# A change to a kernel

A Trainium2 kernel in raw Bass for eight cores. Each change is traced through the code before it is run; then its result is given, and at the end why.

## The inputs

From the reference program:

~~~python
D_MODEL = 1024
BATCH = 1
SEQ = 512
DEPTH = 2
N_HEADS = 16
D_NOPE = 64
D_V = 64
D_CQ = 256
D_CKV = 128
IDX_HEADS = 8
IDX_DIM = 64
TOPK_MAX = 256
Q_BLOCK = 128
W_IN_COLS = D_CQ + D_CKV + IDX_DIM + IDX_HEADS
CONV_WIDTH = 31
D_FF = 4 * D_MODEL
NUM_BUCKETS = 32
MAX_EXACT = 16
MAX_DISTANCE = 128
EPS = 1e-6
N_ATTN_LAYERS = (DEPTH + 1) // 2
N_CONV_LAYERS = DEPTH // 2
kernel_name = "dsa_conformer_interleaved_hybrid"
_drawn_inputs = setup_inputs
def setup_inputs(seed: int = 0) -> dict:
    key = jax.random.key(seed)
    ks = iter(jax.random.split(key, 32))
    nrm = lambda shape, scale: jax.random.normal(next(ks), shape, jnp.float32) * scale
    gain = lambda shape: 1.0 + 0.05 * jax.random.normal(next(ks), shape, jnp.float32)
    nA, nB, D = N_ATTN_LAYERS, N_CONV_LAYERS, D_MODEL
    return {
        "x": nrm((BATCH, SEQ, D), 1.0),
        "norm_mix": gain((DEPTH, D)),
        "norm_mlp": gain((DEPTH, D)),
        "norm_final": gain((D,)),
        "rel_bias": nrm((NUM_BUCKETS, N_HEADS), 0.5),
        "attn_w_in": nrm((nA, D, W_IN_COLS), D ** -0.5),
        "attn_q_norm": gain((nA, D_CQ)),
        "attn_kv_norm": gain((nA, D_CKV)),
        "attn_kidx_norm": gain((nA, IDX_DIM)),
        "attn_w_qidx": nrm((nA, D_CQ, IDX_HEADS * IDX_DIM), D_CQ ** -0.5),
        "attn_w_uq": nrm((nA, D_CQ, N_HEADS * D_NOPE), D_CQ ** -0.5),
        "attn_w_uk": nrm((nA, D_CKV, N_HEADS, D_NOPE), D_CKV ** -0.5),
        "attn_w_uv": nrm((nA, D_CKV, N_HEADS, D_V), D_CKV ** -0.5),
        "attn_w_o": nrm((nA, N_HEADS * D_V, D), (N_HEADS * D_V) ** -0.5),
        "conv_w_pw1": nrm((nB, D, 2 * D), D ** -0.5),
        "conv_b_pw1": nrm((nB, 2 * D), 0.02),
        "conv_w_dw": nrm((nB, CONV_WIDTH, D), CONV_WIDTH ** -0.5),
        "conv_b_dw": nrm((nB, D), 0.02),
        "conv_ln_g": gain((nB, D)),
        "conv_ln_b": nrm((nB, D), 0.02),
        "conv_w_pw2": nrm((nB, D, D), D ** -0.5),
        "conv_b_pw2": nrm((nB, D), 0.02),
        "mlp_w_up": nrm((DEPTH, D, D_FF), D ** -0.5),
        "mlp_w_down": nrm((DEPTH, D_FF, D), D_FF ** -0.5),
    }
def setup_inputs(seed=0):
    import zlib
    import numpy as np
    out = dict(_drawn_inputs(seed))
    spreads = {}
    factors = {'attn_kv_norm': 3.133,
     'conv_b_pw1': 6.557,
     'conv_b_dw': 3.889,
     'conv_ln_b': 7.811,
     'conv_b_pw2': 4.455,
     'conv_ln_g': 3.833}
    for name, (base, spread) in spreads.items():
        noise = np.random.default_rng([zlib.crc32(name.encode()), seed]).standard_normal(out[name].shape)
        drawn = base * np.exp(spread * noise) if base else spread * noise
        out[name] = __import__('jax').numpy.asarray(drawn.astype(out[name].dtype))
    for name, factor in factors.items():
        out[name] = (out[name] * factor).astype(out[name].dtype)
    return out
~~~

## The kernel

This version passes the check below. Parts that the changes do not touch are left out, as marked.

~~~python
from contextlib import ExitStack
import concourse.bass as bass
from concourse import mybir
from concourse.alu_op_type import AluOpType as ALU
F32 = mybir.dt.float32
ACT = mybir.ActivationFunctionType
AXIS = mybir.AxisListType
CORES = 8
P = 128
SEQ, D, D_FF = 512, 1024, 4096
KT = D // P
HEADS, D_HEAD = 16, 64
# ... lines 13 to 17 left out
NB, MAX_DISTANCE = 32, 128
TAPS = 31
EPS = 1e-6
MASKED, NOT_YET, TAKEN = -1e30, -3e38, -3.4e38
OWN = SEQ // CORES
HALO = 32
ROWS = OWN + HALO
# ... lines 25 to 32 left out
GROUPS = D_FF // FF
C_WO, C_MLP0 = 0, 4
C_PW1 = C_MLP0 + 8 * GROUPS
# ... lines 36 to 38 left out
RING, EARLY = 18, 10
def mlp_chunk(layer, kind, j):
    first = (C_MLP0, C_MLP1)[layer]
    if kind == "up":
        return first + (4 * j if j < 2 else 8 * j - 8)
# ... lines 44 to 64 stand in the diff
    with ctx:
        def sb(name, shape, dt=F32):
            return ctx.enter_context(nc.sbuf_tensor(name, shape, dt))
        def sem(name):
            return ctx.enter_context(nc.semaphore(name))
        ring = sb("ring", [P, RING, CHUNK])
        attn_b = sb("attn_b", [P, 4096])
        sa = sb("sa", [P, 4096])
        sc = sb("sc", [P, 5120])
        x = sb("x", [ROWS, D])
# ... lines 75 to 81 stand in the diff
        attn_a = ring[:, EARLY:RING, :].rearrange("p c n -> p (c n)")
        band = tiles(attn_a[0:ROWS, 0:HEADS * BAND], BAND)
        ckv = tiles(attn_a[:, 3584:4096], P)
        lg = tiles(attn_a[0:ROWS, 4096:4096 + HEADS * SEQ], SEQ)
        val = tiles(attn_a[:, 12288:16384], HEADS * D_HEAD)
# ... lines 87 to 92 left out
        cq, kid, kidT = sa[0:ROWS, 1344:1600], tiles(sa[:, 1600:2112], P), sa[:, 2112:2624]
        relu_s = tiles(sa[0:ROWS, 2624:3648], SEQ)
        score = sc[0:ROWS, 0:512]
        pT, oT, o = tiles(sc[:, 1536:2304], KB * ROWS), tiles(sc[:, 3840:4608], ROWS), tiles(sc[0:ROWS, 512:768], P)
        caus = sc[0:ROWS, 4608:5120]
# ... lines 98 to 115 stand in the diff
        y = sc[0:OWN, 3584:4608]
        v5, ms9, v10, r10 = small[:, 0:5], small[:, 5:14], small[:, 14:24], small[:, 24:34]
        sso = small[0:ROWS, 34:35]
        wsc = small[0:ROWS, 40:48]
        m8 = small[0:ROWS, 48:56]
# ... lines 121 to 127 stand in the diff
        (vec_in, own_in, xo_in, rel_in, caus_in, wq_in, wu_in, rev_out, band_in, bias_in, out_done, const_rdy,
         win_rdy, sqk_rdy, ssum_add, ss_mm, rev_mm, rev_rdy, kv_mm, own_mm, stat_rdy, own_stat, ckv_rdy,
# ... lines 130 to 138 stand in the diff
                "kv_mm", "own_mm", "stat_rdy", "own_stat", "ckv_rdy", "kid_rdy", "cq_rdy", "kT_mm", "kT_rdy",
                "cqT_mm", "cqT_rdy", "qi_mm", "qi_rdy", "qh_mm", "qh_rdy", "sc_mm", "sc_relu", "sc_acc", "taken",
# ... lines 141 to 150 stand in the diff
            return vec[:, v + k:v + k + 1]
        def at(c):
            return ring[:, c % RING, :]
        def chunk_wait(engine, c):
            engine.wait_ge(ring_in[c % RING], 16 * (c // RING + 1))
        def product_wait(engine, layer, kind, j):
# ... lines 157 to 168 stand in the diff
            elif c >= EARLY + 6:
                sp.wait_ge(pv_mm, HEADS)
            elif c >= EARLY + 2:
                sp.wait_ge(pt_mm, 4 * (c - EARLY - 1))
            elif c >= EARLY:
                sp.wait_ge(kT_mm, 2)
                sp.wait_ge(bias_added, HEADS)
        block = ctx.enter_context(nc.Block())
        @block.sync
        def _(sp):
            sp.dma_start(vec[:, :], vectors).then_inc(vec_in, 16)
            for i, (first, end) in enumerate(X_PARTS):
                sp.dma_start(xkT[:, first:end, :], keys_t[:, first:end, :]).then_inc(x_in[i], 16)
                sp.dma_start(win[:, first:end, :], w_in[:, first:end, :]).then_inc(x_in[i], 16)
                if i == 1:
                    sp.dma_start(xoT[:, :, :], own_t).then_inc(own_in, 16)
            sp.dma_start(x[:, :], own_x).then_inc(xo_in, 16)
            sp.dma_start(wqidx[:, :, :], w_qidx).then_inc(wq_in, 16)
            sp.dma_start(wuq[:, :, :], w_uq).then_inc(wu_in, 16)
            sp.dma_start(caus, causal).then_inc(caus_in, 16)
            sp.dma_start(wuk[:, :, :], w_uk).then_inc(wu_in, 16)
            sp.dma_start(wuv, w_uv).then_inc(wu_in, 16)
            sp.wait_ge(rev_rdy, 1)
            sp.dma_start(rev_dram.ap(), revs).then_inc(rev_out, 16)
            sp.wait_ge(rev_out, 16)
            skewed = bass.AP(tensor=rev_dram, offset=0, ap=[[1, ROWS], [REV, HEADS], [1, BAND]])
            sp.dma_start(band[:, :, :], skewed).then_inc(band_in, 16)
            for c in range(CHUNKS):
                slot_free(sp, c)
# ... lines 198 to 204 stand in the diff
            sp.dma_start(out, y).then_inc(out_done, 16)
            sp.wait_ge(out_done, 16)
        @block.gpsimd
        def _(pool):
            pool.memset(ident[:, :], 0.0).then_inc(const_rdy, 1)
            pool.memset(ones[:, :], 1.0).then_inc(const_rdy, 1)
            pool.wait_ge(const_rdy, 2)
            pool.affine_select(out=ident[:, :], in_=ident[:, :], compare_op=ALU.not_equal, fill=1.0, base=0,
                               pattern=[[-1, P]], channel_multiplier=1).then_inc(const_rdy, 1)
            for k in range(KT):
                pool.wait_ge(sqk_rdy, k + 1)
                if k == 0:
                    pool.tensor_scalar(ssum, sqk[:, 0, :], 1.0, 1.0, ALU.mult, ALU.mult).then_inc(ssum_add, 1)
                else:
                    pool.wait_ge(ssum_add, k)
                    pool.tensor_tensor(ssum, ssum, sqk[:, k % 2, :], ALU.add).then_inc(ssum_add, 1)
            pool.wait_ge(band_in, 16)
# ... lines 222 to 236 stand in the diff
            def square_root(dst, src):
                roots[0] += 1
                act.wait_ge(inv_rdy, roots[0])
                act.activation(dst, src, ACT.Sqrt).then_inc(root_rdy, 1)
            act.dma_start(relb, rel_bias).then_inc(rel_in, 16)
            act.dma_start(onehot, buckets).then_inc(rel_in, 16)
            def load_table(function):
                tables[0] += 1
                act.activation(small[:, 231:232], ones[:, 0:1], function).then_inc(table_rdy, 1)
                act.wait_ge(table_rdy, tables[0])
            tables = [0]
            act.wait_ge(const_rdy, 2)
            load_table(ACT.Sqrt)
            for k in range(KT):
# ... lines 251 to 253 left out
                act.activation(sqk[:, k % 2, :], xkT[:, k, :], ACT.Square, scale=D ** -0.5).then_inc(sqk_rdy, 1)
            act.wait_ge(xo_in, 16)
            act.activation(junk[0:ROWS, :], x[:, :], ACT.Square, scale=D ** -0.5, accum_out=sso).then_inc(own_stat, 1)
# ... lines 257 to 263 left out
            act.wait_ge(ones_rdy, 2)
# ... lines 265 to 268 left out
            for b in range(KB):
                act.activation(ckv[:, b, :], ps[:, b, 0:D_CKV], ACT.Copy, scale=r10[:, b:b + 1]).then_inc(ckv_rdy, 1)
            act.wait_ge(kT_mm, 1)
            act.activation(ckvT, ps[:, 6, :], ACT.Copy, scale=col(V_KVN)).then_inc(kT_rdy, 1)
            act.wait_ge(qi_mm, 1)
            act.activation(qiT.rearrange("p k n -> p (k n)"), ps[:, 4, 0:4 * ROWS], ACT.Copy).then_inc(qi_rdy, 1)
            def queries(n):
                act.wait_ge(qh_mm, n + 1)
                act.activation(qhT[:, 4 * n:4 * n + 4, :].rearrange("p k n -> p (k n)"), ps[:, 1 + n, 0:4 * ROWS], ACT.Copy,
                               scale=D_HEAD ** -0.5).then_inc(qh_rdy, 1)
# ... lines 279 to 303 left out
            for t in range(HEADS + 5):
# ... lines 305 to 309 left out
                if 0 <= h < HEADS:
# ... lines 311 to 313 left out
                    act.activation(pT[:, h % 2, :], ps[:, h % 2, 0:KB * ROWS], ACT.Copy).then_inc(pt_rdy, 1)
                if t % 2 == 0 and t >= 6:
                    pair = (t - 6) // 2
                    act.wait_ge(ot_mm, pair + 1)
                    act.activation(oT[:, pair, :], ps[:, 4 + pair % 2, 0:ROWS], ACT.Copy).then_inc(ot_rdy, 1)
            def norm_stat(n, rows):
                act.wait_ge(x_rdy, 2 * n + 2)
                act.activation(squares[0:rows, :] if n else junk[0:rows, :], x[0:rows, :], ACT.Square, scale=D ** -0.5,
                               accum_out=ms[n][0:rows, :]).then_inc(ss_rdy, 1)
            def mlp(layer):
# ... lines 324 to 343 left out
                take_hidden(0)
                for j in range(GROUPS):
                    if j + 2 < GROUPS:
                        take_rows(j + 2)
                    if j + 1 < GROUPS:
# ... lines 349 to 389 stand in the diff
                act.activation(dsq[:, t], dev[:, t], ACT.Square, scale=D ** -0.5).then_inc(dsq_rdy, 1)
            load_table(ACT.Sqrt)
            square_root(root, inv)
            load_table(ACT.Silu)
            for k in range(KT):
                t = slice(OWN * k, OWN * k + OWN)
                act.wait_ge(z_rdy, k // HALF + 1)
                act.activation(sz[:, t], z[:, t], ACT.Silu, scale=col(V_LNG, k), bias=col(V_LNB, k)).then_inc(silu_rdy, 1)
# ... lines 398 to 406 left out
            act.wait_ge(rr_rdy, 4)
            act.activation(y[:, 512:1024], y[:, 512:1024], ACT.Copy, scale=rr[3][0:OWN, :]).then_inc(y_rdy, 1)
        @block.vector
        def _(dve):
            links = [0]
            def link(ins):
                links[0] += 1
                ins.then_inc(chain, 1)
                dve.wait_ge(chain, links[0])
# ... lines 416 to 424 left out
            def row_inverse_root(dst, mean_square, rows):
                v = v10[0:rows, 0:1]
                link(dve.tensor_scalar(v, mean_square, EPS, None, ALU.add))
                return inverse_root(dst, v, inv10[0:rows, 0:1], root10[0:rows, 0:1], step10[0:rows, 0:1])
# ... lines 429 to 434 stand in the diff
                dve.tensor_scalar(win[:, k, :], win[:, k, :], col(V_MIX0, k), None, ALU.mult).then_inc(win_rdy, 1)
            dve.wait_ge(own_stat, 1)
            dve.wait_ge(ones_rdy, 3)
            dve.tensor_scalar(v10[0:ROWS, 9:10], sso, EPS, None, ALU.add)
# ... lines 439 to 450 left out
            for ins in own_scaled:
                ins.then_inc(cq_rdy, 1)
# ... lines 453 to 455 left out
            for n in range(2):
                dve.tensor_scalar(cqT[:, n, :], ps[:, 5, 128 * n:128 * n + ROWS], col(V_QN, n), None, ALU.mult).then_inc(
                    cqT_rdy, 1)
            for b in range(KB):
                dve.wait_ge(ckv_rdy, b + 1)
                dve.tensor_scalar(tiles(kid[:, b, :], IDX_DIM), ps[:, b, D_CKV:KV_COLS].unsqueeze(1).to_broadcast([P, 2, IDX_DIM]),
                                  r10[:, 4 + b:5 + b], None, ALU.mult).then_inc(kid_rdy, 1)
            dve.wait_ge(kT_mm, 2)
            dve.tensor_scalar(kidT, ps[:, 7, :], col(V_KIN), None, ALU.mult).then_inc(kT_rdy, 1)
# ... lines 465 to 482 left out
            for t in range(HEADS + 4):
# ... lines 484 to 489 left out
                if t % 2 == 1 and t >= 5:
                    pair = (t - 5) // 2
                    two = slice(2 * pair, 2 * pair + 2)
# ... lines 493 to 498 left out
                    dve.tensor_tensor(tiles(o[:, pair % 2, :], D_HEAD), tiles(ps[0:ROWS, 2 + pair % 2, 0:P], D_HEAD),
                                      rsum[:, two].unsqueeze(2).to_broadcast([ROWS, 2, D_HEAD]), ALU.mult).then_inc(o_rdy, 1)
            dve.wait_ge(halo_mm, 1)
# ... lines 502 to 504 left out
            dve.wait_ge(used, C_MLP0)
            for half in range(2):
                t = slice(512 * half, 512 * half + 512)
                dve.tensor_tensor(x[0:OWN, t], own_half(half), x[0:OWN, t], ALU.add).then_inc(x_rdy, 1)
            def scaled_tiles(n, dst, rows, gain):
                for half in range(2):
                    dve.wait_ge(xt_mm, 2 * n + half + 1)
                    four = slice(4 * half, 4 * half + 4)
                    dve.tensor_tensor(dst[:, four, :], tiles(ps[:, 2 + half, 0:4 * rows], rows),
                                      vec[:, gain + 4 * half:gain + 4 * half + 4].unsqueeze(2).to_broadcast([P, 4, rows]),
                                      ALU.mult).then_inc(xg_rdy, 1)
# ... lines 516 to 518 left out
            dve.reciprocal(rr[0], ms[0]).then_inc(rr_rdy, 1)
            dve.wait_ge(rr_rdy, 1)
            dve.wait_ge(halo_mm, 2)
# ... lines 522 to 526 left out
            for half in range(2):
                t = slice(512 * half, 512 * half + 512)
                dve.scalar_tensor_tensor(x[0:OWN, t], own_half(half), rr[0][0:OWN, :], x[0:OWN, t], ALU.mult,
                                         ALU.add).then_inc(x_rdy, 1)
# ... lines 531 to 609 stand in the diff
            link(dve.tensor_scalar(mean, ps[:, 4, 0:OWN], 1.0 / D, None, ALU.mult))
            for half in range(2):
                t = slice(HALF * OWN * half, HALF * OWN * (half + 1))
                dve.tensor_tensor(tiles(dev[:, t], OWN), tiles(conv[:, t], OWN), over(mean, HALF), ALU.subtract).then_inc(
# ... lines 614 to 618 left out
            for half in range(2):
                t = slice(HALF * OWN * half, HALF * OWN * (half + 1))
                zt = tiles(z[:, t], OWN)
                dve.tensor_tensor(zt, tiles(dev[:, t], OWN), over(rstd, HALF), ALU.mult).then_inc(z_rdy, 1)
            dve.wait_ge(bp2_add, 1)
            dve.wait_ge(used, C_MLP1)
            for half in range(2):
                t = slice(512 * half, 512 * half + 512)
                dve.tensor_tensor(x[0:OWN, t], own_half(half), x[0:OWN, t], ALU.add).then_inc(x_rdy, 1)
# ... lines 628 to 630 left out
            dve.reciprocal(rr[2][0:OWN, :], ms[2][0:OWN, :]).then_inc(rr_rdy, 1)
            dve.wait_ge(rr_rdy, 3)
            product_wait(dve, 1, "down", GROUPS - 1)
            for half in range(2):
                t = slice(512 * half, 512 * half + 512)
                dve.scalar_tensor_tensor(x[0:OWN, t], own_half(half), rr[2][0:OWN, :], x[0:OWN, t], ALU.mult,
                                         ALU.add).then_inc(x_rdy, 1)
            dve.wait_ge(nfin_in, 16)
# ... lines 639 to 649 left out
        def _(pe):
            def keep_clock(pause, bank):
                for _ in range(PAUSES[pause]):
                    pe.matmul(ps[:, bank, 0:P], ones[:, :], ones[:, :], start=True, stop=True)
# ... lines 654 to 747 left out
            def own_product(side, w, bank, first, last):
                n = w.shape[1] // 2
                for half in range(2):
                    mm = pe.matmul(ps[OWN * half:OWN * half + OWN, bank, 0:n], side, w[:, n * half:n * half + n],
                                   start=first, stop=last)
                return mm
            def halo_product(side, w, bank, first, last):
                n = w.shape[1] // 4
                for q in range(4):
                    mm = pe.matmul(ps[HALO * q:HALO * q + HALO, bank, 0:n], side, w[:, n * q:n * q + n], start=first, stop=last)
                return mm
            def out_product(pair):
# ... lines 760 to 762 left out
                w, first, last = tiles(at(c), D)[:, pair % 2, :], pair == 0, pair == KT - 1
# ... lines 764 to 802 left out
            def product(c, own, halo, own_bank, halo_bank, first, last):
                chunk_wait(pe, c)
                w = tiles(at(c), D)
                def own_rows():
                    own_product(own[0], w[:, 0, :], own_bank, first, False)
                    return own_product(own[1], w[:, 1, :], own_bank, False, last)
                def halo_rows():
                    halo_product(halo[0], w[:, 0, :], halo_bank, first, False)
                    return halo_product(halo[1], w[:, 1, :], halo_bank, False, last)
# ... lines 812 to 822 left out
            def mlp(layer):
                xs = x3g if layer else xg
                def up(j):
# ... lines 826 to 828 left out
                    for part in range(4):
                        if j == 0 and part % 2 == 0:
                            pe.wait_ge(xg_rdy, 4 * layer + part // 2 + 1)
                        two = [xs[:, 2 * part + i, :] for i in range(2)]
# ... lines 833 to 845 left out
                def own_side(j, f):
                    first = P * (f % 4) + OWN * (f // 4)
                    return hid_own[j % 2][:, first:first + OWN]
                def halo_side(j, f):
                    first = P * (f % 2) + HALO * (f // 2)
                    return hid_halo[j % 2][:, first:first + HALO]
                def down(j):
                    pe.wait_ge(hid_rdy, GROUPS * layer + j + 1)
                    for part in range(4):
                        two = range(2 * part, 2 * part + 2)
# ... lines 856 to 860 left out
                by_feature(0)
                for j in range(GROUPS):
                    if j + 2 < GROUPS:
                        up(j + 2)
# ... lines 865 to 921 stand in the diff
            for half in range(2):
                pe.wait_ge(dsq_rdy, half + 1)
                last = pe.matmul(ps[:, 5, 0:HALF * OWN], ones[:, :], dsq[:, HALF * OWN * half:HALF * OWN * (half + 1)],
                                 start=half == 0, stop=half == 1)
            last.then_inc(var_mm, 1)
            keep_clock("gated rows", 0)
            for part in range(4):
                pe.wait_ge(silu_rdy, 2 * part + 2)
# ... lines 930 to 934 left out
def kernel(**inputs):
# ... lines 936 to 954 left out
    weights = _np.stack(
# ... lines 956 to 958 left out
    def cols(v):
        return v.reshape(-1, P).T
    w_in = a["attn_w_in"][0]
    c_q, c_kv, k_idx, w_idx = _np.split(w_in, [D_CQ, D_CQ + D_CKV, D_CQ + D_CKV + IDX_DIM], axis=1)
# ... lines 963 to 969 stand in the diff
                    * (NB - near)).astype(_np.int32)
    bucket = _np.where(dist < near, dist, _np.minimum(large, NB - 1))
    buckets = (bucket[None, :] == _np.arange(NB)[:, None]).astype(_np.float32)
    buckets[NB - 1] -= 1.0
    shared = {
        "w_in": by_partition(_np.concatenate([c_kv, k_idx, c_q, w_idx], axis=1)),
        "rel_bias": _np.ascontiguousarray(a["rel_bias"]), "buckets": buckets,
# ... lines 977 to 983 stand in the diff
    maps = []
    for core in range(CORES):
        newest = OWN * core + OWN - 1
        keys = _np.zeros((SEQ, D), _np.float32)
# ... lines 988 to 990 left out
        visible = (slots[None, :] <= SEQ - 1 - rows[:, None]) & (token[None, :] >= 0)
        halo = _np.full((P, 1), 1.0 if core else 0.0, _np.float32)
        maps.append({"keys_t": by_partition(keys.T), "own_t": by_partition(own.T), "own_x": own,
                     "causal": _np.where(visible, 0.0, NOT_YET).astype(_np.float32),
# ... lines 995 to 1001 stand in the diff
    r = _run(nc, maps, core_ids=list(range(CORES)))
    return _np.concatenate([r.results[c]["out"][::-1] for c in range(CORES)])[None]
~~~

## The check

Each version is built for the chip and then run in the instruction-level simulator with its race detector on. The run must end, and the outputs must be finite and agree with the reference within bounds. A version can fail by a data race, a semaphore race, a deadlock, NaN or inf, wrong values, a read of memory that it has not written, or a refusal by the build. The simulator fills memory that was never written with NaN and refuses most reads of bytes that still belong to an earlier tile. The race detector takes semaphore waits and drains, with what follows from them, as order. Queue order serves between TensorE's matmuls and transposes, except in the row-tile case below; on another engine it does not order a compute instruction's write after an earlier compute instruction's read, whatever the distance. It also counts as data races, when nothing orders them, two engines on one PSUM bank and 32-partition quadrant, reads included; two matmuls from different row tiles of one tiling mode into one bank and quadrant; and two Pool instructions in which different Q7 cores both read or both write the same 16 partitions, the cores being counted from each operand's start partition. A wait on an engine's compute instruction covers its earlier compute instructions. Most reads of SBUF or PSUM bytes last written under another tensor's name are refused, padding included.

## Change 1, to the kernel above

~~~diff
--- before.py
+++ after.py
@@ -44,21 +44,15 @@
     return first + min(8 * j + 12, 8 * GROUPS - 4 * (GROUPS - j))
 V_MIX0, V_MLP0, V_MIX1, V_MLP1, V_QN, V_BDW, V_LNG, V_LNB, V_DW = 0, 8, 16, 24, 32, 34, 42, 50, 58
 V_KVN = V_DW + KT * TAPS
-V_KIN, V_HALO, V_ALL = V_KVN + 1, V_KVN + 2, V_KVN + 3
-BATCH = 4
-TAP_GROUPS, FIRST_SUMMED = 4, 2
-SCALAR_BATCHES = ((1, 3, 5, 7), (1, 3, 5, 7), (1, 3), (1, 3, 7))
-VECTOR_BATCHES = (((0,), (2,), (4,), (6,)), ((0,), (2,), (4,), (6,)), ((0, 2), (4, 6), (5, 7)), ((0, 2), (4, 5, 6)))
-SUM_ORDER = {2: ("v0", "s0", "v1", "s1", "v2"), 3: ("s0", "v0", "s1", "s2", "v1")}
-SCALAR_DONE = [sum(len(b) for b in SCALAR_BATCHES[:g]) for g in range(TAP_GROUPS)]
-VECTOR_DONE = {2: 0, 3: len(VECTOR_BATCHES[2])}
-def summed(g, name):
-    return (len(SUM_ORDER[2]) if g == 3 else 0) + SUM_ORDER[g].index(name) + 1
-TAP_STEPS = 11
+V_KIN, V_PW1 = V_KVN + 1, V_KVN + 2
+V_HALO, V_ALL = V_PW1 + 2 * KT, V_PW1 + 2 * KT + 1
+UNITS, BATCH, BATCHES, ACT_PLACES = 4, 2, 6, 16
+ACT_TAPS = BATCH * BATCHES
 HALF = KT // 2
 PAUSES = {"first inputs": 8, "projection norms": 9, "key latents": 4, "index queries": 6, "exponentials": 8,
-          "first probabilities": 3, "deviations": 5, "gated rows": 14, "second pointwise sums": 8}
-def program(nc, keys_t, own_t, own_x, causal, vectors, w_in, rel_bias, buckets, w_qidx, w_uq, w_uk, w_uv, b_pw1,
+          "first probabilities": 3, "deviations": 5, "gated rows": 14, "second pointwise sums": 8,
+          "attention's sums": 8, "first MLP's sums": 7}
+def program(nc, keys_t, own_t, own_x, causal, vectors, w_in, rel_bias, buckets, w_qidx, w_uq, w_uk, w_uv,
             b_pw2, norm_final, weights, out):
     rev_dram = nc.dram_tensor("reversed_bias", (HEADS, REV), F32, kind="Internal")
     ctx = ExitStack()
@@ -75,7 +69,7 @@
         vec = sb("vec", [P, V_ALL])
         ident = sb("ident", [P, P])
         ones = sb("ones", [P, P])
-        small = sb("small", [P, 240])
+        pick, small = sb("pick", [ROWS, P]), sb("small", [P, 240])
         ps = ctx.enter_context(nc.psum_tensor("ps", [P, 8, 512], F32))
         def tiles(ap, n):
             return ap.rearrange("p (k n) -> p k n", n=n)
@@ -98,18 +92,16 @@
         sqk, ssum = tiles(sc[:, 0:1024], SEQ), sc[:, 1024:1536]
         junk = sc[:, 2304:3328]
         relb, onehot, revs = sc[0:NB, 3328:3344], sc[0:NB, 3344:3344 + REV], sc[0:HEADS, 3840:3840 + REV]
-        bp1, bp2, nfin = tiles(sa[0:ROWS, 0:2048], 512), sa[0:OWN, 2048:3072], sa[0:OWN, 3072:4096]
+        bp2, nfin = sa[0:OWN, 2048:3072], sa[0:OWN, 3072:4096]
         relu_own, relu_halo = tiles(attn_b[:, 0:1024], 512), tiles(attn_b[:, 1024:1536], 256)
         hid_own = [attn_b[:, 1536 + 512 * b:2048 + 512 * b] for b in range(2)]
         hid_halo = [attn_b[:, 2560 + 256 * b:2816 + 256 * b] for b in range(2)]
         xg = tiles(sc[:, 1024:1792], ROWS)
-        h3T, ag, u = tiles(sc[:, 1792:2560], ROWS), tiles(sc[0:ROWS, 2560:3584], 512), tiles(sc[0:ROWS, 3584:4096], 256)
+        h3T = tiles(sc[:, 1792:2560], ROWS)
+        glu_own, glu_halo = tiles(sc[:, 2560:3072], 256), tiles(sc[:, 3072:3328], P)
+        gate = sc[:, 3328:3712].rearrange("p (b m n) -> p b m n", b=2, n=ROWS)
         uT, conv, dev, dsq = tiles(sc[:, 4096:4864], ROWS), sc[:, 0:512], sc[:, 512:1024], sc[:, 1024:1536]
-        act_taps, tap_sums, dve_taps = ([attn_b[:, 512 * i:512 * i + 512].rearrange("p (m j n) -> p m j n", m=2, n=OWN)
-                                         for i in r] for r in (range(4), range(4, 6), range(6, 8)))
-        extra_taps = sc[:, 1792:2304].rearrange("p (m j n) -> p m j n", m=2, n=OWN)
-        vec_taps = {2: (*tap_sums, dve_taps[0]), 3: (dve_taps[1], act_taps[3])}
-        further_taps = {2: dve_taps[1], 3: extra_taps}
+        act_taps = [attn_b[:, 256 * i:256 * i + 256].rearrange("p (m j n) -> p m j n", m=2, n=OWN) for i in range(ACT_PLACES)]
         z, sz, squares = sc[:, 2560:3072], sc[:, 3072:3584], sc[:, 2560:3584]
         x3g = tiles(sc[:, 1536:2048], OWN)
         last_squares = tiles(sc[0:OWN, 0:1024], 512)
@@ -121,7 +113,7 @@
         rmax, nmax, sums, rsum = (small[0:ROWS, 56 + 16 * i:72 + 16 * i] for i in range(4))
         ms, rr = [small[0:ROWS, 120 + i:121 + i] for i in range(4)], [small[0:ROWS, 124 + i:125 + i] for i in range(4)]
         ms3 = [small[0:OWN, 222 + i:223 + i] for i in range(2)]
-        mean = small[:, 128:192]
+        mean, rr2 = small[:, 128:192], small[:, 232:234]
         inv, root, step = (sc[:, 1536 + OWN * i:1536 + OWN * i + OWN] for i in range(3))
         inv10, root10, step10 = (small[:, 192 + 10 * i:202 + 10 * i] for i in range(3))
         variance, rstd = sc[:, 1728:1792], sc[:, 4608:4672]
@@ -130,9 +122,9 @@
          kid_rdy, cq_rdy, kT_mm, kT_rdy, cqT_mm, cqT_rdy, qi_mm, qi_rdy, qh_mm, qh_rdy, sc_mm, sc_relu, sc_acc, taken,
          mask_rdy, ql_mm, ql_rdy, lg_mm, lg_rdy, bias_added, lgd_rdy, nm_rdy, ex_rdy, rc_rdy, pt_mm, pt_rdy, pv_mm,
          o_rdy, ot_mm, ot_rdy, x_rdy, ss_rdy, rr_rdy, used, xt_mm, xg_rdy, relu_rdy, hid_rdy, ht_mm,
-         halo_mm, chain, ag_rdy, sig_rdy, u_rdy, ut_mm, ut_rdy, tap, mean_mm, dev_rdy, dsq_rdy,
+         halo_mm, chain, glu_mm, glu_own_rdy, glu_halo_rdy, gate_rdy, u_rdy, ut_mm, tap, mean_mm, dev_rdy, dsq_rdy,
          var_mm, z_rdy, silu_rdy, bp2_add, table_rdy, act_taps_rdy, conv_rdy, val_mm, val_rdy, inv_rdy, root_rdy,
-         ones_rdy, y_rdy, nfin_in, batch_summed, vec_taps_rdy) = (
+         ones_rdy, y_rdy, nfin_in, batch_summed, pick_rdy, pick_mm, rr2_rdy) = (
             sem(name) for name in (
                 "vec_in", "own_in", "xo_in", "rel_in", "caus_in", "wq_in", "wu_in", "rev_out", "band_in", "bias_in",
                 "out_done", "const_rdy", "win_rdy", "sqk_rdy", "ssum_add", "ss_mm", "rev_mm", "rev_rdy",
@@ -141,10 +133,10 @@
                 "mask_rdy", "ql_mm", "ql_rdy", "lg_mm", "lg_rdy", "bias_added", "lgd_rdy", "nm_rdy", "ex_rdy",
                 "rc_rdy", "pt_mm", "pt_rdy", "pv_mm", "o_rdy", "ot_mm", "ot_rdy", "x_rdy", "ss_rdy", "rr_rdy",
                 "used", "xt_mm", "xg_rdy", "relu_rdy", "hid_rdy", "ht_mm",
-                "halo_mm", "chain", "ag_rdy", "sig_rdy", "u_rdy", "ut_mm", "ut_rdy", "tap", "mean_mm",
+                "halo_mm", "chain", "glu_mm", "glu_own_rdy", "glu_halo_rdy", "gate_rdy", "u_rdy", "ut_mm", "tap", "mean_mm",
                 "dev_rdy", "dsq_rdy", "var_mm", "z_rdy", "silu_rdy", "bp2_add", "table_rdy", "act_taps_rdy",
                 "conv_rdy", "val_mm", "val_rdy", "inv_rdy", "root_rdy", "ones_rdy", "y_rdy", "nfin_in",
-                "batch_summed", "vec_taps_rdy"))
+                "batch_summed", "pick_rdy", "pick_mm", "rr2_rdy"))
         x_in = [sem(f"x_in{i}") for i in range(len(X_PARTS))]
         ring_in = [sem(f"ring_in{i}") for i in range(RING)]
         def col(v, k=0):
@@ -157,12 +149,11 @@
             engine.wait_ge(used, mlp_chunk(layer, kind, j) + 4)
         def own_half(half):
             return ps[OWN * half:OWN * half + OWN, 6, :]
-        def tap_added(g, number):
-            return TAP_STEPS * g + (3, 7, 9, 11)[number]
-        def batch_sums(g):
-            return ps[:, 4 + g, :].rearrange("p (m j n) -> p m j n", m=2, n=OWN)
-        def in_batch(b):
-            return min(BATCH, TAPS - BATCH * b)
+        def unit_sums(g):
+            return ps[:, 6 + g % 2, 0:256].rearrange("p (m j n) -> p m j n", m=2, n=OWN)
+        def values_and_gates(g):
+            return ps[:, 4 + g % 2, 0:4 * ROWS].rearrange("p (m s n) -> p m s n", m=2, n=ROWS)
+        U_STEPS = 3
         def slot_free(sp, c):
             if c >= RING:
                 sp.wait_ge(used, c - RING + 1)
@@ -198,7 +189,6 @@
                 sp.dma_start(at(c), weights[c]).then_inc(ring_in[c % RING], 16)
                 if c == C_MLP0 + 12:
                     sp.wait_ge(x_rdy, 2)
-                    sp.dma_start(bp1.rearrange("p k n -> p (k n)"), b_pw1.to_broadcast([ROWS, 2 * D])).then_inc(bias_in, 16)
                     sp.dma_start(bp2, b_pw2.to_broadcast([OWN, D])).then_inc(bias_in, 16)
                     sp.dma_start(nfin, norm_final.to_broadcast([OWN, D])).then_inc(nfin_in, 16)
             sp.wait_ge(y_rdy, 2)
@@ -222,15 +212,10 @@
             for h in range(HEADS):
                 pool.wait_ge(lg_rdy, h + 1)
                 pool.tensor_tensor(lg[:, h, NEAR:SEQ], lg[:, h, NEAR:SEQ], band[:, h, :], ALU.add).then_inc(bias_added, 1)
-            pool.wait_ge(bias_in, 32)
+            pool.wait_ge(bias_in, 16)
             pool.wait_ge(xt_mm, 4)
             pool.wait_ge(ss_rdy, 2)
             pool.tensor_tensor(x[0:OWN, :], x[0:OWN, :], bp2, ALU.add).then_inc(bp2_add, 1)
-            for g in range(4):
-                pool.wait_ge(sig_rdy, g + 1)
-                if g >= 2:
-                    pool.wait_ge(ut_mm, g - 1)
-                pool.tensor_tensor(u[:, g % 2, :], ag[:, g % 2, 0:256], ag[:, g % 2, 256:512], ALU.mult).then_inc(u_rdy, 1)
         @block.scalar
         def _(act):
             roots = [0]
@@ -349,41 +334,43 @@
                         take_hidden(j + 1)
             norm_stat(0, ROWS)
             mlp(0)
+            load_table(ACT.Sqrt)
             norm_stat(1, ROWS)
             square_root(root10[0:ROWS, 0:1], inv10[0:ROWS, 0:1])
-            def gate(g):
-                act.wait_ge(ag_rdy, g + 1)
-                act.activation(ag[:, g % 2, 256:512], ag[:, g % 2, 256:512], ACT.Sigmoid).then_inc(sig_rdy, 1)
+            load_table(ACT.Sigmoid)
+            def scale_rows(g):
+                act.wait_ge(used, C_PW1 + 2 * g + 2)
+                act.wait_ge(rr2_rdy, 1)
+                if g >= 2:
+                    act.wait_ge(ut_mm, g - 1)
+                act.activation(glu_own[:, g % 2, :], ps[:, g % 2, 0:256], ACT.Copy, scale=rr2[:, 0:1]).then_inc(glu_own_rdy, 1)
+            def gates(g):
+                act.wait_ge(ut_mm, g + 1)
+                if g >= 2:
+                    act.wait_ge(u_rdy, U_STEPS * (g - 1))
+                for m in range(2):
+                    act.activation(gate[:, g % 2, m, :], values_and_gates(g)[:, m, 1, :], ACT.Sigmoid,
+                                   bias=col(V_PW1 + KT, 2 * g + m)).then_inc(gate_rdy, 1)
             def multiply_taps(g, number):
-                b = SCALAR_BATCHES[g][number]
-                if g > FIRST_SUMMED:
-                    if number < len(SCALAR_BATCHES[g - 1]):
-                        act.wait_ge(batch_summed, summed(g - 1, f"s{number}"))
-                elif g:
-                    act.wait_ge(tap, tap_added(g - 1, number))
+                batch = BATCHES * g + number
+                if batch >= ACT_PLACES:
+                    act.wait_ge(batch_summed, batch - ACT_PLACES + 1)
                 for m in range(2):
-                    for i in range(BATCH * b, BATCH * b + in_batch(b)):
-                        w = col(V_DW, TAPS * (2 * g + m) + i)
-                        first = number == i - BATCH * b == 0
-                        last = act.activation(act_taps[number][:, m, i - BATCH * b, :], uT[:, 2 * g + m, i:i + OWN],
-                                              ACT.Identity, scale=w, bias=col(V_BDW, 2 * g + m) if first else 0.0)
+                    for j in range(BATCH):
+                        i = BATCH * number + j
+                        last = act.activation(act_taps[batch % ACT_PLACES][:, m, j, :], uT[:, 2 * g + m, i:i + OWN], ACT.Identity,
+                                              scale=col(V_DW, TAPS * (2 * g + m) + i), bias=0.0 if i else col(V_BDW, 2 * g + m))
                 last.then_inc(act_taps_rdy, 1)
-            gate(0)
-            def take_gated(g):
-                act.wait_ge(ut_mm, g + 1)
-                half = tiles(ps[:, 2 + g % 2, 0:2 * ROWS], ROWS)
-                two = slice(2 * g, 2 * g + 2)
-                act.activation(uT[:, two, 0:OWN], half[:, :, 0:OWN], ACT.Copy).then_inc(ut_rdy, 1)
-                act.activation(uT[:, two, OWN:ROWS], half[:, :, OWN:ROWS], ACT.Copy, scale=col(V_HALO)).then_inc(ut_rdy, 1)
-            take_gated(0)
-            for g in range(4):
-                act.wait_ge(ut_rdy, 2 * g + 2)
-                for number in range(len(SCALAR_BATCHES[g])):
+            scale_rows(0)
+            gates(0)
+            for g in range(UNITS):
+                act.wait_ge(u_rdy, U_STEPS * (g + 1))
+                for number in range(BATCHES):
                     multiply_taps(g, number)
-                    if number == min(2, len(SCALAR_BATCHES[g]) - 1) and g < TAP_GROUPS - 1:
-                        gate(g + 1)
-                if g < TAP_GROUPS - 1:
-                    take_gated(g + 1)
+                    if number == BATCHES - 2 and g < UNITS - 1:
+                        scale_rows(g + 1)
+                if g < UNITS - 1:
+                    gates(g + 1)
             for half in range(2):
                 t = slice(HALF * OWN * half, HALF * OWN * (half + 1))
                 act.wait_ge(dev_rdy, half + 1)
@@ -429,6 +416,11 @@
             dve.memset(v10[:, 9:10], 1.0).then_inc(ones_rdy, 1)
             dve.memset(ms9[:, 8:9], 1.0).then_inc(ones_rdy, 1)
             dve.memset(v5[:, 4:5], 1.0).then_inc(ones_rdy, 1)
+            dve.wait_ge(const_rdy, 3)
+            dve.tensor_copy(tiles(pick[0:OWN, :], OWN), ident[0:OWN, 0:OWN].unsqueeze(1).to_broadcast([OWN, 2, OWN])).then_inc(
+                pick_rdy, 1)
+            dve.tensor_copy(tiles(pick[OWN:ROWS, :], HALO),
+                            ident[OWN:ROWS, OWN:ROWS].unsqueeze(1).to_broadcast([HALO, 4, HALO])).then_inc(pick_rdy, 1)
             dve.wait_ge(vec_in, 16)
             for k in range(KT):
                 dve.wait_ge(x_in[X_PART[k]], 32)
@@ -531,79 +523,57 @@
             scaled_tiles(1, h3T, ROWS, V_MIX1)
             dve.wait_ge(ss_rdy, 2)
             row_inverse_root(rr[1], ms[1], ROWS).then_inc(rr_rdy, 1)
-            dve.wait_ge(rr_rdy, 2)
-            dve.wait_ge(bias_in, 32)
-            def gates(g):
-                dve.wait_ge(used, C_PW1 + 2 * g + 2)
+            dve.wait_ge(pick_mm, 1)
+            dve.tensor_copy(rr2, ps[:, 7, 0:2]).then_inc(rr2_rdy, 1)
+            dve.wait_ge(rr2_rdy, 1)
+            def scale_halo(g):
+                dve.wait_ge(glu_mm, g + 1)
                 if g >= 2:
-                    dve.wait_ge(u_rdy, g - 1)
-                dve.scalar_tensor_tensor(ag[:, g % 2, :], ps[0:ROWS, g % 2, :], rr[1], bp1[:, g, :], ALU.mult,
-                                         ALU.add).then_inc(ag_rdy, 1)
-            def windows(g, b):
-                n = in_batch(b)
-                w = uT[:, 2 * g:2 * g + 2, BATCH * b:BATCH * b + OWN]
-                weights_of = tiles(vec[:, V_DW + 2 * g * TAPS:V_DW + (2 * g + 2) * TAPS], TAPS)[:, :, BATCH * b:BATCH * b + n]
-                return (bass.AP(tensor=w.tensor, offset=w.offset, ap=[w.ap[0], w.ap[1], [1, n], w.ap[2]]),
-                        weights_of.unsqueeze(3).to_broadcast([P, 2, n, OWN]))
-            def convolve(g):
-                sums, first = tap_sums[g % 2], TAP_STEPS * g
-                def multiply(number, dst):
-                    dve.tensor_tensor(dst, *windows(g, VECTOR_BATCHES[g][number][0]), ALU.mult).then_inc(tap, 1)
-                def add(products, after):
-                    dve.wait_ge(tap, first + after)
-                    n = products.shape[2]
-                    dve.tensor_tensor(sums[:, :, 0:n, :], sums[:, :, 0:n, :], products, ALU.add).then_inc(tap, 1)
-                def add_scalar_taps(number, after):
-                    dve.wait_ge(act_taps_rdy, SCALAR_DONE[g] + number + 1)
-                    add(act_taps[number][:, :, 0:in_batch(SCALAR_BATCHES[g][number]), :], after)
-                dve.wait_ge(ut_rdy, 2 * g + 2)
-                multiply(0, sums)
-                multiply(1, dve_taps[0])
-                add_scalar_taps(0, 1)
-                multiply(2, dve_taps[1])
-                add(dve_taps[0], 3)
-                dve.wait_ge(tap, first + 5)
-                multiply(3, dve_taps[0])
-                add_scalar_taps(1, 5)
-                gates(g + 1)
-                add(dve_taps[1], 7)
-                add_scalar_taps(2, 8)
-                add(dve_taps[0], 9)
-                add_scalar_taps(3, 10)
-                dve.wait_ge(tap, first + TAP_STEPS)
-                dve.tensor_reduce(tiles(conv, OWN)[:, 2 * g:2 * g + 2, :], sums.rearrange("p m j n -> p m n j"), AXIS.X,
-                                  ALU.add).then_inc(conv_rdy, 1)
-            def take_sums(g):
-                dve.wait_ge(batch_summed, summed(g, SUM_ORDER[g][-1]))
-                dve.tensor_reduce(tiles(conv, OWN)[:, 2 * g:2 * g + 2, :], batch_sums(g).rearrange("p m j n -> p m n j"), AXIS.X,
-                                  ALU.add).then_inc(conv_rdy, 1)
-            def multiply_for_sums(g):
-                dve.wait_ge(ut_rdy, 2 * g + 2)
-                for number, batches in enumerate(VECTOR_BATCHES[g]):
-                    dst, further = vec_taps[g][number], further_taps[g]
-                    if g == 3 and number == 0:
-                        dve.wait_ge(vec_taps_rdy, VECTOR_DONE[3])
-                    if number:
-                        dve.wait_ge(vec_taps_rdy, VECTOR_DONE[g] + number)
-                    last = dve.tensor_tensor(dst, *windows(g, batches[0]), ALU.mult)
-                    for b in batches[1:]:
-                        n = in_batch(b)
-                        link(dve.tensor_tensor(further[:, :, 0:n, :], *windows(g, b), ALU.mult))
-                        last = dve.tensor_tensor(dst[:, :, 0:n, :], dst[:, :, 0:n, :], further[:, :, 0:n, :], ALU.add)
-                        if b != batches[-1]:
-                            link(last)
-                    last.then_inc(vec_taps_rdy, 1)
-                    if g == FIRST_SUMMED and number == 0:
-                        gates(g + 1)
-                    if g > FIRST_SUMMED and number == 0:
-                        take_sums(FIRST_SUMMED)
-            gates(0)
-            for g in range(FIRST_SUMMED):
-                convolve(g)
-            dve.wait_ge(conv_rdy, FIRST_SUMMED)
-            for g in range(FIRST_SUMMED, TAP_GROUPS):
-                multiply_for_sums(g)
-            take_sums(TAP_GROUPS - 1)
+                    dve.wait_ge(ut_mm, g - 1)
+                dve.tensor_scalar(glu_halo[:, g % 2, :], ps[:, 2 + g % 2, 0:P], rr2[:, 1:2], None, ALU.mult).then_inc(
+                    glu_halo_rdy, 1)
+            def gate_values(g):
+                dve.wait_ge(gate_rdy, 2 * g + 2)
+                for m in range(2):
+                    dve.scalar_tensor_tensor(uT[:, 2 * g + m, :], values_and_gates(g)[:, m, 0, :], col(V_PW1, 2 * g + m),
+                                             gate[:, g % 2, m, :], ALU.add, ALU.mult).then_inc(u_rdy, 1)
+                dve.wait_ge(u_rdy, U_STEPS * g + 2)
+                rows = uT[:, 2 * g:2 * g + 2, OWN:ROWS]
+                dve.tensor_scalar(rows, rows, col(V_HALO), None, ALU.mult).then_inc(u_rdy, 1)
+            taps_added = [0]
+            def add_taps(g, taps):
+                for i in taps:
+                    for m in range(2):
+                        t = 2 * g + m
+                        total, window = conv[:, OWN * t:OWN * t + OWN], uT[:, t, i:i + OWN]
+                        if i == ACT_TAPS:
+                            ins = dve.tensor_scalar(total, window, col(V_DW, TAPS * t + i), None, ALU.mult)
+                        else:
+                            dve.wait_ge(tap, taps_added[0] - 1)
+                            ins = dve.scalar_tensor_tensor(total, window, col(V_DW, TAPS * t + i), total, ALU.mult, ALU.add)
+                        ins.then_inc(tap, 1)
+                        taps_added[0] += 1
+            def add_unit_sums(g):
+                dve.wait_ge(batch_summed, BATCHES * (g + 1))
+                dve.wait_ge(tap, 2 * (TAPS - ACT_TAPS) * (g + 1))
+                total = tiles(conv[:, 2 * OWN * g:2 * OWN * g + 2 * OWN], OWN)
+                link(dve.tensor_tensor(total, total, unit_sums(g)[:, :, 0, :], ALU.add))
+                dve.tensor_tensor(total, total, unit_sums(g)[:, :, 1, :], ALU.add).then_inc(conv_rdy, 1)
+            scale_halo(0)
+            gate_values(0)
+            early = ACT_TAPS + 10
+            for g in range(UNITS):
+                dve.wait_ge(u_rdy, U_STEPS * (g + 1))
+                add_taps(g, range(ACT_TAPS, early))
+                if g >= 2:
+                    add_unit_sums(g - 2)
+                if g < UNITS - 1:
+                    scale_halo(g + 1)
+                add_taps(g, range(early, TAPS))
+                if g < UNITS - 1:
+                    gate_values(g + 1)
+            add_unit_sums(UNITS - 2)
+            add_unit_sums(UNITS - 1)
             def over(t, n):
                 return t.unsqueeze(1).to_broadcast([P, n, OWN])
             dve.wait_ge(mean_mm, 1)
@@ -865,57 +835,79 @@
                     if j + 1 < GROUPS:
                         by_feature(j + 1)
                     down(j)
+            keep_clock("attention's sums", 0)
             transposed_rows(0, ROWS)
             mlp(0)
+            keep_clock("first MLP's sums", 0)
             transposed_rows(1, ROWS)
-            def gated_tiles(g):
-                pe.wait_ge(u_rdy, g + 1)
+            def first_pointwise(g):
+                def own_rows(part):
+                    for t in range(4):
+                        k = 4 * part + t
+                        last = own_product(h3T[:, k, 0:OWN], tiles(at(C_PW1 + 2 * g + part), 512)[:, t, :], g % 2, k == 0, k == KT - 1)
+                        if g and k == 1:
+                            by_channel(g - 1)
+                    return last
+                def halo_rows(part):
+                    for t in range(4):
+                        k = 4 * part + t
+                        last = halo_product(h3T[:, k, OWN:ROWS], tiles(at(C_PW1 + 2 * g + part), 512)[:, t, :], 2 + g % 2, k == 0,
+                                            k == KT - 1)
+                    return last
                 if g >= 2:
-                    pe.wait_ge(ut_rdy, 2 * g - 2)
-                for t in range(2):
-                    last = pe.transpose(ps[:, 2 + g % 2, ROWS * t:ROWS * t + ROWS], u[:, g % 2, P * t:P * t + P],
-                                        ident[0:ROWS, 0:ROWS])
+                    pe.wait_ge(glu_own_rdy, g - 1)
+                    pe.wait_ge(glu_halo_rdy, g - 1)
+                if g == 0:
+                    pe.wait_ge(xg_rdy, 3)
+                chunk_wait(pe, C_PW1 + 2 * g)
+                own_rows(0)
+                halo_rows(0).then_inc(used, 1)
+                if g == 0:
+                    pe.wait_ge(xg_rdy, 4)
+                chunk_wait(pe, C_PW1 + 2 * g + 1)
+                halo_rows(1).then_inc(glu_mm, 1)
+                if g == 0:
+                    pe.wait_ge(pick_rdy, 2)
+                    pe.wait_ge(rr_rdy, 2)
+                    pe.matmul(ps[:, 7, 0:1], pick[0:OWN, :], rr[1][0:OWN, :], start=True, stop=True)
+                    pe.matmul(ps[:, 7, 1:2], pick[OWN:ROWS, :], rr[1][OWN:ROWS, :], start=True, stop=True).then_inc(pick_mm, 1)
+                own_rows(1).then_inc(used, 1)
+            def by_channel(g):
+                pe.wait_ge(glu_own_rdy, g + 1)
+                pe.wait_ge(glu_halo_rdy, g + 1)
+                if g >= 2:
+                    pe.wait_ge(u_rdy, U_STEPS * (g - 1))
+                dst = values_and_gates(g)
+                for m in range(2):
+                    pe.transpose(dst[:, m, :, 0:OWN], glu_own[:, g % 2, P * m:P * m + P], tiles(ident[:, :], OWN))
+                last = pe.transpose(dst[:, :, :, OWN:ROWS].rearrange("p m s n -> p s m n"), glu_halo[:, g % 2, :],
+                                    ident.rearrange("p (s m n) -> p s m n", s=2, m=2))
                 last.then_inc(ut_mm, 1)
+            def sum_taps(g, numbers):
+                for number in numbers:
+                    batch = BATCHES * g + number
+                    pe.wait_ge(act_taps_rdy, batch + 1)
+                    if g >= 2 and number == 0:
+                        pe.wait_ge(conv_rdy, g - 1)
+                    pe.matmul(unit_sums(g), ident[:, :], act_taps[batch % ACT_PLACES], start=number == 0,
+                              stop=number == BATCHES - 1).then_inc(batch_summed, 1)
             def mean_sums(g):
                 pe.wait_ge(conv_rdy, g + 1)
                 for m in range(2 * g, 2 * g + 2):
                     last = pe.matmul(ps[:, 4, 0:OWN], ones[:, :], conv[:, OWN * m:OWN * m + OWN], start=m == 0,
                                      stop=m == KT - 1)
                 return last
-            for g in range(4):
-                if g >= 2:
-                    pe.wait_ge(ag_rdy, g - 1)
-                for part in range(2):
-                    c = C_PW1 + 2 * g + part
-                    if g == 0:
-                        pe.wait_ge(xg_rdy, 3 + part)
-                    chunk_wait(pe, c)
-                    for t in range(4):
-                        k = 4 * part + t
-                        if k == 2 and g:
-                            gated_tiles(g - 1)
-                        last = pe.matmul(ps[0:ROWS, g % 2, :], h3T[:, k, :], at(c)[:, 512 * t:512 * t + 512],
-                                         start=k == 0, stop=k == KT - 1)
-                    last.then_inc(used, 1)
-            def sum_batch(g, name):
-                number = int(name[1])
-                if name[0] == "s":
-                    pe.wait_ge(act_taps_rdy, SCALAR_DONE[g] + number + 1)
-                    batch, taps = act_taps[number], in_batch(SCALAR_BATCHES[g][number])
-                else:
-                    pe.wait_ge(vec_taps_rdy, VECTOR_DONE[g] + number + 1)
-                    batch, taps = vec_taps[g][number], in_batch(VECTOR_BATCHES[g][number][0])
-                first, last = (summed(g, SUM_ORDER[g][i]) for i in (0, -1))
-                pe.matmul(batch_sums(g)[:, :, 0:taps, :], ident[:, :], batch[:, :, 0:taps, :], start=summed(g, name) == first,
-                          stop=summed(g, name) == last).then_inc(batch_summed, 1)
-            for n, name in enumerate(SUM_ORDER[2]):
-                sum_batch(2, name)
-                if n == 1:
-                    gated_tiles(3)
+            for g in range(3):
+                first_pointwise(g)
+            sum_taps(0, range(BATCHES))
+            first_pointwise(3)
+            sum_taps(1, range(2))
+            by_channel(3)
+            sum_taps(1, range(2, BATCHES))
+            sum_taps(2, range(BATCHES))
             mean_sums(0)
             mean_sums(1)
-            for name in SUM_ORDER[3]:
-                sum_batch(3, name)
+            sum_taps(3, range(BATCHES))
             mean_sums(2)
             mean_sums(3).then_inc(mean_mm, 1)
             keep_clock("deviations", 0)
@@ -963,7 +955,7 @@
     vectors = [cols(a["norm_mix"][0]), cols(a["norm_mlp"][0]), cols(a["norm_mix"][1]), cols(a["norm_mlp"][1]),
                cols(a["attn_q_norm"][0]), cols(a["conv_b_dw"][0]), cols(a["conv_ln_g"][0]), cols(a["conv_ln_b"][0]),
                a["conv_w_dw"][0][::-1].T.reshape(KT, P, TAPS).transpose(1, 0, 2).reshape(P, KT * TAPS),
-               cols(a["attn_kv_norm"][0]), _np.concatenate([a["attn_kidx_norm"][0]] * 2)[:, None]]
+               cols(a["attn_kv_norm"][0]), _np.concatenate([a["attn_kidx_norm"][0]] * 2)[:, None], cols(a["conv_b_pw1"][0])]
     dist = _np.maximum(ROWS - 1 + MAX_DISTANCE - _np.arange(REV), 0)
     near = NB // 2
     large = near + (_np.log(_np.maximum(dist, 1).astype(_np.float32) / near) / _np.float32(_math.log(MAX_DISTANCE / near))
@@ -977,7 +969,6 @@
         "w_qidx": by_partition(a["attn_w_qidx"][0]), "w_uq": by_partition(a["attn_w_uq"][0]),
         "w_uk": by_partition(a["attn_w_uk"][0].transpose(1, 2, 0).reshape(HEADS * D_HEAD, D_CKV)),
         "w_uv": _np.ascontiguousarray(a["attn_w_uv"][0].reshape(D_CKV, HEADS * D_HEAD)),
-        "b_pw1": _np.ascontiguousarray(a["conv_b_pw1"][0].reshape(2, 4, 256).transpose(1, 0, 2)).reshape(1, 2 * D),
         "b_pw2": _np.ascontiguousarray(a["conv_b_pw2"]), "norm_final": a["norm_final"].reshape(1, D), "weights": weights}
     xs = a["x"][0]
     rows, slots = _np.arange(ROWS), _np.arange(SEQ)
@@ -995,7 +986,7 @@
                      "vectors": _np.ascontiguousarray(_np.concatenate(vectors + [halo], axis=1)), **shared})
     nc = _bacc.Bacc("TRN2", target_bir_lowering=False, num_devices=1)
     names = ("keys_t", "own_t", "own_x", "causal", "vectors", "w_in", "rel_bias", "buckets", "w_qidx", "w_uq",
-             "w_uk", "w_uv", "b_pw1", "b_pw2", "norm_final", "weights")
+             "w_uk", "w_uv", "b_pw2", "norm_final", "weights")
     args = [nc.dram_tensor(n, maps[0][n].shape, _mybir.dt.float32, kind="ExternalInput").ap() for n in names]
     args.append(nc.dram_tensor("out", (OWN, D), _mybir.dt.float32, kind="ExternalOutput").ap())
     program(nc, *args)
~~~

### Trace

1. Hunks in order.
   - Constants: V_PW1 and 16 bias columns in `vec`; UNITS=4, BATCH=2, BATCHES=6, ACT_PLACES=16, so ACT_TAPS=12; two new pauses.
   - Buffers: new `pick` [96,128]; `glu_own` sc 2560:3072, `glu_halo` 3072:3328, `gate` 3328:3712; 16 tap places of 256 columns in attn_b; `rr2` small 232:234. `bp1`, `ag` and `u` are gone.
   - Semaphores: four out, seven in.
   - PSUM: unit sums in banks 6/7, transposed values and gates in 4/5, own products in 0/1, halo products in 2/3, pick in bank 7.
   - SP and Pool: no bp1 load, `bias_in` 16, no gating product on Pool.
   - ACT: extra table loads, row scaling, sigmoid, taps 0–11.
   - DVE: pick build, halo scaling, gating, taps 12–30, unit sums.
   - PE: new first pointwise, `by_channel`, `sum_taps`, order of units; two keep_clock calls.
   - Host: b_pw1 moves into `vectors`.

2. Space and names. CHUNK is 2048 (`512 * t` for four t). Bytes per partition: ring 147456, attn_b 16384, sa 16384, sc 20480, x 4096, vec 325×4=1300, ident 512, ones 512, pick 512, small 960. The total is 208596, against about 208 KiB, so it fits. The semaphore tuple and the name list agree: `chain, glu_mm, glu_own_rdy, glu_halo_rdy, gate_rdy, u_rdy, ut_mm, tap` and `pick_rdy, pick_mm, rr2_rdy` stand in one order. `cols(b_pw1)` gives 16 columns after kidx, then halo, matching V_PW1 and V_HALO.

3. Layout of the product. `own_product` puts columns 0:256 (values) on partitions 0–63 and 256:512 (gates) on 64–127; `halo_product` puts quarter q on 32q. A transpose of glu_own block m gives column 64s+n, which goes to `dst[:, m, :, 0:OWN]` viewed [128,2,64]. The halo column is 32(2s+m)+n, and the `p s m n` view matches it. The bias indices 2g+m and KT+2g+m fit the old (2,4,256) split. Three transposes with a cleared bank harm nothing, as none accumulates.

4. Is `rr2` right and legal? `pick[k,64h+n]` is the identity for own rows, and rows 64–95 repeat ident[64:96,64:96] four times, so column 0 is the own-row factor and column 1 the halo-row factor. PE waits `pick_rdy` 2 and `rr_rdy` 2. Both matmuls write all quadrants of bank 7 from different rows: K=64 at row 0 and K=32 at row 64. The race rule names different row tiles of one tiling mode; here the row sizes are 64 and 32, two modes. The second start clears bits, not column 0's data. DVE reads only after `pick_mm`. This stays the access with the least margin.

5. Old contents of reused bytes. `norm_stat(1)` writes squares, sc 2560:3584, on ACT. glu_own is written by ACT after `rr2_rdy`, which follows DVE's `ss_rdy` 2 through PE, so the write is ordered. glu_halo is written by DVE after `ss_rdy` 2. The gate write follows too. attn_b held layer 0's hidden tiles, read by PE; ACT's taps follow `u_rdy`, `ut_mm` and so PE's earlier reads. Layer 1 rewrites attn_b, and the product wait on `used` covers the tap matmuls. mean, var, z, sz and y overlap old bytes only behind `mean_mm` and later waits.

6. First pointwise, g=0. Bank 2 held DVE's source for the first half of h3T; `xg_rdy` 3 comes after that read, and bank 3 is written only at g=1, after `xg_rdy` 4. Bank 7's earlier halo sums were read by DVE before `rr_rdy` 2. `used` still rises by two per unit; the second chunk's increment comes after `own_rows(1)`, its last reader.

7. Could the PE order deadlock? fp(1) at k=1 runs by_channel(0), needing glu_own_rdy 1 and glu_halo_rdy 1, from fp(0) only. fp(2) runs by_channel(1): ACT's scale_rows(1) comes after batches 0–4, which wait for no place, and needs used C_PW1+4; DVE's scale_halo(1) needs glu_mm 2. sum_taps(0) needs act_taps_rdy 6. fp(3) runs by_channel(2): scale_rows(2) follows batches 6–10 and needs ut_mm 1. In unit 2, batch 16 waits batch_summed 1, already met by sum_taps(0). DVE's add_unit_sums(0) needs batch_summed 6 and tap 38. PE then does two batches of unit 1 and by_channel(3), with u_rdy 6 and glu_own_rdy 4, after scale_rows(3) on used C_PW1+8. sum_taps(2) waits conv_rdy 1, just produced.
   Last unit: batches 18–23 wait batch_summed 3–8. add_unit_sums(1) needs 12, add_unit_sums(2) needs 18, and the final one needs 24, which sum_taps(3) supplies before mean_sums(2). No cycle turns up.

8. Double buffers. gates(2) waits u_rdy 3, the end of unit 0; scale_rows(2) and scale_halo(2) wait ut_mm 1; fp(2) waits both glu semaphores at 1; by_channel(2) waits u_rdy 3, and DVE's gating itself waited for both sigmoids. Each reuse has its last reader behind it.

9. Banks between engines. ACT reads bank 4/5 for both m before DVE reads it, through gate_rdy 2g+2. DVE reads bank 6 for unit 0 while sum_taps(2) waits conv_rdy 1; bank 7 likewise waits conv_rdy 2. Does mean_sums in bank 4 meet readers of unit 2? sum_taps(2) has waited act_taps_rdy 18, which follows u_rdy 9, so both readers are finished. The mean accumulates over an interruption by sum_taps(3) in another bank. The variance in bank 5 comes later still.

10. DVE taps. Instruction n waits tap ≥ n−1, which covers n−2, its own accumulator's writer. i=12 starts each total without reading it. Windows reach 30+64=94 ≤ 96. ACT's i=0 alone adds the depthwise bias. Taps 0–11 and 12–30 make 31. The in-place halo multiply waits u_rdy 3g+2, and readers wait 3g+3. One input at most is in PSUM for each DVE instruction.

11. Removed waits. bp2 alone now raises `bias_in`, so 16 is full. DVE still waits `bp2_add` before changing x. The keep_clock writes to bank 0 follow PE's waits on ACT's reads: `hid_rdy` is printed for the MLP, while the probability wait is in left-out lines. The bank 0 reads seen after attention are none.

12. Weighing. No fault is met in the printed lines. The riskiest new access is the pair of pick matmuls in bank 7; their differing row sizes keep them outside the one-mode rule, and `dve.wait_ge(pick_mm, 1)` orders the read. Residual doubt lies in the multi-dimensional transpose operands and in unseen lines. The forecast is a pass.

Verdict before the run: it passes the check (chance of passing: 83 in 100).

### Result

The version passed the check. It also gave the right result on a Trainium2 chip.

## Why change 1 passed

A near version failed with a data race:

~~~text
PsumBankConflict: PSUM bank conflict (core 0): DVE READ(ps) and the earlier Activation READ(ps) both use PSUM bank 4, partitions 0-31, and nothing orders them: the earlier instruction is Activation instruction #131 and engine DVE is only synchronized with Activation instructions through #130.
Prior Instruction I-578 : ACT Activation out=[dt.float32@sc_set+3424:[[5120, 128], [1, 96]]] in=[dt.float32@ps_set+2336:[[4096, 128], [1, 96]], dt.float32@vec_set+317:[[325, 128], [1, 1]], 1, 0] func=ActivationFunctionType.Sigmoid  update:S[gate_rdy]++1
[cut]
~~~

From that version to this one:

~~~diff
--- before.py
+++ after.py
@@ -534,6 +534,6 @@
                     glu_halo_rdy, 1)
             def gate_values(g):
+                dve.wait_ge(gate_rdy, 2 * g + 2)
                 for m in range(2):
-                    dve.wait_ge(gate_rdy, 2 * g + m + 1)
                     dve.scalar_tensor_tensor(uT[:, 2 * g + m, :], values_and_gates(g)[:, m, 0, :], col(V_PW1, 2 * g + m),
                                              gate[:, g % 2, m, :], ALU.add, ALU.mult).then_inc(u_rdy, 1)
~~~

The place where the near version broke is the gating on PSUM banks 4 and 5. `values_and_gates(g)` keeps values and gates of both m in one bank, `ps[:, 4 + g % 2, 0:4 * ROWS]`. ACT reads the gate half for m=0 and m=1 and raises `gate_rdy` once each; DVE then reads the value half of the same bank. The passing version waits once, before the loop: `dve.wait_ge(gate_rdy, 2 * g + 2)`. Both sigmoids are then done before DVE touches the bank.

The near version waited `2 * g + m + 1` inside the loop. For m=0 of unit 0 that is 1, so DVE could read bank 4 while the second sigmoid was still reading it. The message names that pair: DVE READ against Activation #131, with DVE synchronized only through #130. The prior instruction reads `ps_set+2336`, which is 4·512 + 288: bank 4, m=1, gate half. It writes `sc_set+3424`, which is 3328 + 96, gate m=1.

The rule comes from the message and the PSUM page alike: two engines in one bank and 32-partition quadrant collide, reads against reads included, even at disjoint columns. The version shown also ran correctly on a chip; the near version on a chip is not run.

The trace in hindsight. The forecast was right. Step 9 decided it: it says ACT reads bank 4/5 for both m before DVE does, "through gate_rdy 2g+2", which is the line that the near version lacked.

Step 12 puts its doubt elsewhere: "The riskiest new access is the pair of pick matmuls in bank 7". The one near version shown failed instead on the gate and value reads of bank 4; that does not measure the risk of the pick pair.

Recounted and holding: 208596 bytes in step 2, tap 38 (2·19) and batches 18 to 23 waiting 3 to 8 in step 7, window end 94 in step 10.

Step 11 leans on left-out lines for bank 0. Its sentence "The bank 0 reads seen after attention are none" is false as written: `scale_rows` in the diff reads `ps[:, g % 2, 0:256]`, which is bank 0 for units 0 and 2. Those reads do no harm to the two new `keep_clock` calls, because `scale_rows(0)` waits for `used` of the first pointwise product, which PE issues after both calls. The pass settles, for the simulator, the doubts about the transpose operands and the pick pair's row tiles; the chip gave the right result too.

To carry over. When a new layout puts operands for two engines into one PSUM bank, check that the second engine waits for the first engine's last read of the whole bank, not just for the one tile it consumes.
